# A change to a kernel

A Trainium2 kernel in raw Bass. Each change is traced through the code before it is run; then its result is given, and at the end why.

## The inputs

From the reference program:

~~~python
D_MODEL = 1024
BATCH = 1
SEQ = 1024
DEPTH = 2
DEC_BATCH = 1
DEC_SEQ = 32
PAST_LEN = 256
CHUNK = 64
HEAD_DIM = 64
SWA_HEADS = 8
SWA_KV_HEADS = 2
SWA_GROUP = SWA_HEADS // SWA_KV_HEADS
WINDOW = 128
WIN_CHUNKS = WINDOW // CHUNK
FOX_HEADS = 8
FOX_QBLK = 128
D_FF = 4 * D_MODEL
ROPE_THETA = 10000.0
EPS = 1e-6
SCALE = HEAD_DIM ** -0.5
W_QS = SWA_HEADS * HEAD_DIM
W_KS = SWA_KV_HEADS * HEAD_DIM
W_QF = FOX_HEADS * HEAD_DIM
SPLITS = tuple(np.cumsum([W_QS, W_KS, W_KS, W_QF, W_QF, W_QF]).tolist())
N_IN = SPLITS[-1] + FOX_HEADS
MIX_WIDTH = W_QS + W_QF
kernel_name = "hymba_swa_sink_fox_stream_step"
_drawn_inputs = setup_inputs
def setup_inputs(seed: int = 0) -> dict:
    key = jax.random.key(seed)
    ks = jax.random.split(key, 24)
    f32 = jnp.float32
    keep = min(WINDOW, PAST_LEN)
    nrm = lambda k, shape, s=1.0: (jax.random.normal(k, shape, f32) * s).astype(f32)
    return {
        "x_prompt": nrm(ks[0], (BATCH, SEQ, D_MODEL)),
        "x_sample": nrm(ks[1], (DEC_BATCH, DEC_SEQ, D_MODEL)),
        "c_prompt": nrm(ks[2], (BATCH, D_MODEL)),
        "c_sample": nrm(ks[3], (DEC_BATCH, D_MODEL)),
        "cache_swa_k": nrm(ks[4], (DEPTH, DEC_BATCH, keep, SWA_KV_HEADS, HEAD_DIM)),
        "cache_swa_v": nrm(ks[5], (DEPTH, DEC_BATCH, keep, SWA_KV_HEADS, HEAD_DIM)),
        "cache_fox_k": nrm(ks[6], (DEPTH, DEC_BATCH, PAST_LEN, FOX_HEADS, HEAD_DIM)),
        "cache_fox_v": nrm(ks[7], (DEPTH, DEC_BATCH, PAST_LEN, FOX_HEADS, HEAD_DIM)),
        "cache_fox_logf": jax.nn.log_sigmoid(nrm(ks[8], (DEPTH, DEC_BATCH, PAST_LEN, FOX_HEADS)) + 2.0),
        "w_in": nrm(ks[9], (DEPTH, D_MODEL, N_IN), D_MODEL ** -0.5),
        "b_forget": 2.0 + nrm(ks[10], (DEPTH, FOX_HEADS), 0.5),
        "sinks": nrm(ks[11], (DEPTH, SWA_HEADS), 0.5),
        "w_out": nrm(ks[12], (DEPTH, MIX_WIDTH, D_MODEL), MIX_WIDTH ** -0.5),
        "w_up": nrm(ks[13], (DEPTH, D_MODEL, D_FF), D_MODEL ** -0.5),
        "w_down": nrm(ks[14], (DEPTH, D_FF, D_MODEL), D_FF ** -0.5),
        "w_ada": nrm(ks[15], (DEPTH, D_MODEL, 6 * D_MODEL), D_MODEL ** -0.5),
        "b_ada": nrm(ks[16], (DEPTH, 6 * D_MODEL), 0.01),
        "g_pre_mix": 1.0 + nrm(ks[17], (DEPTH, D_MODEL), 0.05),
        "g_post_mix": 1.0 + nrm(ks[18], (DEPTH, D_MODEL), 0.05),
        "g_pre_mlp": 1.0 + nrm(ks[19], (DEPTH, D_MODEL), 0.05),
        "g_post_mlp": 1.0 + nrm(ks[20], (DEPTH, D_MODEL), 0.05),
    }
def setup_inputs(seed=0):
    import zlib
    import numpy as np
    out = dict(_drawn_inputs(seed))
    spreads = {}
    factors = {'sinks': 8.0, 'b_ada': 2.828}
    for name, (base, spread) in spreads.items():
        noise = np.random.default_rng([zlib.crc32(name.encode()), seed]).standard_normal(out[name].shape)
        drawn = base * np.exp(spread * noise) if base else spread * noise
        out[name] = __import__('jax').numpy.asarray(drawn.astype(out[name].dtype))
    for name, factor in factors.items():
        out[name] = (out[name] * factor).astype(out[name].dtype)
    return out
~~~

## The kernel

This version passes the check below. Parts that the changes do not touch are left out, as marked.

~~~python
from contextlib import ExitStack
import numpy as np
import concourse.bass as bass
from concourse import mybir
ALU = mybir.AluOpType
ACT = mybir.ActivationFunctionType
AX = mybir.AxisListType
F32 = mybir.dt.float32
F32R = mybir.dt.float32r
BF16 = mybir.dt.bfloat16
P = 128
D = 1024
KT = D // P
SEQ, NEW = 1024, 32
TOK = SEQ + NEW
NCH = 3
CH = TOK // NCH
TT = SEQ // P
# ... lines 19 to 21 left out
HD = 64
NH_S, NKV, NH_F = 8, 2, 8
PAST, WIN = 256, 128
N_IN = 2312
SCALE = HD ** -0.5
EPS = 1e-6
NEG = -1e30
C_QS, C_KS, C_QF, C_KF, C_VF = 0, 512, 768, 1280, 1792
D_FF = 4 * D
HG = 4
# ... lines 32 to 35 left out
N_TM, N_FM, N_WO, N_MLP = 5, 4, 4, 4
# ... lines 37 to 39 left out
TM_COLS = [(C_KS, 256), (C_QS, 256), (C_QS + 256, 256), (C_VF, 256), (C_VF + 256, 264)]
SLOTW = KT * 264
FOX_ORDER = [6, 7, 4, 5, 2, 3, 0, 1]
# ... lines 43 to 49 left out
def build(nc, a):
    ctx = ExitStack()
    with ctx:
# ... lines 53 to 57 left out
        FM = KT * TOK * 4
        hh = at("hh", [P, KT, TOK], F32R, 0)
        hl = at("hl", [P, KT, TOK], F32R, FM)
# ... lines 61 to 75 left out
        qf = at("qf", [P, 4, TOK], F32, o + 25728)
        kf = at("kf", [P, 4, TOK], F32, o + 42624)
        vf = at("vf", [P, TT + 1, 512], F32, o + 59520)
# ... lines 79 to 90 left out
        pbuf = [at(f"pbuf{i}", [P, SEQ], F32, sz + i * 4096) for i in range(2)]
# ... lines 92 to 98 left out
        fvh = at("fvh", [P, TT, 192], F32R, o)
        fvl = at("fvl", [P, TT, 192], F32R, o + 6144)
        q1 = [at("q1a", [P, SEQ], F32R, o + 12288), at("q1b", [P, SEQ], F32R, dz)]
        q2 = [at("q2a", [P, SEQ], F32R, o + 16384), at("q2b", [P, SEQ], F32R, dz + 4096)]
        k1 = [at("k1a", [P, SEQ], F32R, o + 20480), at("k1b", [P, SEQ], F32R, dz + 8192)]
        k2 = [at("k2a", [P, SEQ], F32R, dz + 12288), at("k2b", [P, SEQ], F32R, dz + 16384)]
        pth = [at(f"pth{i}", [P, 8 - 2 * i, 256], F32R, dz + 20480 + i * 16384) for i in range(2)]
        ptl = [at(f"ptl{i}", [P, 8 - 2 * i, 256], F32R, dz + 28672 + i * 14336) for i in range(2)]
# ... lines 107 to 127 left out
        ident = small("ident", [P, P], F32)
        onesd = small("onesd", [P, P], F32)
        tri = small("tri", [P, P], F32)
        cb = small("cb", [P, 512], BF16)
        identb = cb[:, 0:P]
        causb = cb[:, P:2 * P]
        winb = cb[:, 2 * P:4 * P]
        zerob = small("zerob", [P, P], BF16)
# ... lines 136 to 153 left out
        st = small("st", [P, 4, 20], F32)
# ... lines 155 to 160 left out
        ps = nc.alloc_psum_tensor("ps", [P, 8, 512], F32)
        xd = nc.dram_tensor("x_kept", [P, KT, TOK], F32, kind="Internal").ap()
        fd = nc.dram_tensor("f_rows", [NH_F, 2, SEQ], F32, kind="Internal").ap()
        S = {}
        def sm(name):
            if name not in S:
                S[name] = sem(name)
            return S[name]
# ... lines 169 to 205 left out
        NBT = [1 if FOX_ORDER[e % 8] < 4 else 2 for e in range(16)]
        BT = [sum(NBT[:e]) for e in range(17)]
        block = ctx.enter_context(nc.Block())
        @block.sync
        def _(sp):
# ... lines 211 to 224 left out
            with sp.Fori(0, DEPTH) as l:
# ... lines 226 to 250 left out
                for n in range(N_TM + N_FM):
                    c0, w = TM_COLS[n] if n < N_TM else ((C_QF, 256), (C_QF + 256, 256), (C_KF, 256), (C_KF + 256, 256))[n - N_TM]
# ... lines 253 to 261 left out
                sp.dma_start(a["p_fox_v"][l1, :, :].rearrange("l (i p) n -> p (l i) n", p=P), vf[:, 0:TT, :]).then_inc(sm("out_v"), 16)
                sp.dma_start(a["s_fox_v"][l1, :, :].rearrange("l p n -> (l p) n"), vf[NEWP:P, TT, :]).then_inc(sm("out_v"), 16)
# ... lines 264 to 278 left out
                        sp.dma_start(a["s_fox_k"][l1, :, :].rearrange("l p n -> (l p) n"), ko[i % 2][NEWP:P, :]).then_inc(sm(f"ko_out{i % 2}"), 16)
                sp.wait_ge(sm("f_lo"), 2 * (l + 1))
                sp.dma_start(fd, frow[:, :, :].bitcast(F32)).then_inc(sm("f_kept"), 16)
                for b in range(2, 16):
# ... lines 283 to 294 stand in the diff
                    sp.dma_start(t[:, :, :], c_[l1, :, :].rearrange("l (c p) n -> p (l c) n", p=P)).then_inc(sm("cache_in"), 16)
                for d in range(2):
                    sp.dma_start(cks[:, :, d, :], a["cache_swa_k"][l1, :, :].rearrange("l p (g e) -> (l p) g e", g=NKV)).then_inc(sm("cache_in"), 16)
                sp.dma_start(cvs[:, :], a["cache_swa_v"][l1, :, :].rearrange("l p n -> (l p) n")).then_inc(sm("cache_in"), 16)
                wait_apart(sp, ("const_in", 64), ("fo_lo", (l + 1) * 8))
# ... lines 300 to 307 left out
                def load_mlp(m, b):
                    if b < 2:
                        src = a["w_up"][l1, :, bass.ds((m * 2 + b) * 256, 256)].rearrange("l (k p) n -> p (l k) n", p=P)
                    else:
                        src = a["w_down"][l1, bass.ds(m * HG * P, HG * P), (b - 2) * 512:(b - 1) * 512].rearrange("l (k p) n -> p (l k) n", p=P)
                    load_w(l, W_MLP0 + b, src, l * NW + W_MLP0 + m * 4 + b)
# ... lines 314 to 366 left out
        def _(act):
            def copy(out, in_, **kw):
                return act.activation(out, in_, ACT.Copy, **kw)
# ... lines 370 to 415 left out
            with act.Fori(0, DEPTH) as l:
# ... lines 417 to 429 left out
                for q, it in enumerate(PJ):
                    if it[0] == "t":
# ... lines 432 to 443 left out
                        if u < 3:
# ... lines 445 to 447 left out
                            src = ps[:, 4 + nr % 2, 0:n_ * P].rearrange("p (t n) -> p t n", t=n_)[:, :, w0:w1]
# ... lines 449 to 484 left out
                def k_hi(g):
                    r = slice(64 * g, 64 * g + 64)
                    copy(sk1[g][0:64, :], ks[r, 0:SEQ]).then_inc(sm("sk_hi"), 1)
                    copy(sk1[g][64:128, :], ks[r, 0:SEQ]).then_inc(sm("sk_hi"), 1)
                def v_hi(g):
# ... lines 490 to 492 left out
                    src = vs[:, 0:TT, None, 64 * g:64 * g + 64].broadcast_to([P, TT, 2, 64])
                    copy(dst, src).then_inc(sm("sv_hi"), 1)
                def q_hi(w):
                    g, i = w // 8, w % 8
                    if w >= 2:
                        act.wait_ge(sm("s_mm"), l * 16 + w - 1)
                    for d in range(2):
                        r = slice(64 * d, 64 * d + 64)
                        copy(sq1[w % 2][r, d:4:2, :], qs[r, 2 * g:2 * g + 2, i * P:(i + 1) * P], scale=SCALE).then_inc(sm("sq_hi"), 1)
                def expo(w):
                    W = P if w % 8 == 0 else 256
                    s4 = st[:, w % 4, :]
                    act.wait_ge(sm("s_mn"), l * 16 + w + 1)
                    if w >= 2:
                        act.wait_ge(sm("st_mm"), l * 16 + w - 1)
                    else:
                        act.wait_ge(sm("f_kept"), (l + 1) * 16)
                    for x in range(4):
                        ins = act.activation(pbuf[w % 2][:, x * W:(x + 1) * W],
                                             ps[:, 2 * (w % 2) + x // 2, (x % 2) * 256:(x % 2) * 256 + W], ACT.Exp,
                                             bias=s4[:, 4 + x:5 + x], accum_out=s4[:, 8 + x:9 + x])
                    ins.then_inc(sm("s_exp"), 1)
                    act.wait_ge(sm("s_smx"), l * 16 + w + 1)
                    act.activation(s4[:, 12:16], s4[:, 12:16], ACT.Exp).then_inc(sm("s_es"), 1)
                def pt_hi(w):
                    nk = 1 if w % 8 == 0 else 2
                    act.wait_ge(sm("st_mm"), l * 16 + w + 1)
                    if w >= 2:
                        act.wait_ge(sm("so_mm"), l * 16 + w - 1)
                    copy(spth[w % 2][:, 0:nk, :, :],
                         ps[:, 4:4 + nk, :].rearrange("p k (h n) -> p k h n", h=4)).then_inc(sm("st_hi"), 1)
                def o_hi(w):
                    g, i = w // 8, w % 8
                    act.wait_ge(sm("so_mm"), l * 16 + w + 1)
                    copy(hh[:, 2 * g:2 * g + 2, i * P:(i + 1) * P],
# ... lines 528 to 542 stand in the diff
                        k_hi(1)
                    if w == 8:
# ... lines 545 to 601 stand in the diff
                    copy(kft[:, :, c * P:(c + 1) * P], ps[:, c, :].rearrange("p (t n) -> p t n", t=4))
                copy(kft[:, :, PAST:], kf[:, :, SEQ:TOK])
                copy(kst[:, :, 0:WIN], ps[:, 2, 0:256].rearrange("p (g n) -> p g n", g=2))
                for g in range(2):
                    for d in range(2):
                        copy(kst[64 * d:64 * d + 64, g, WIN:], ks_new[64 * g:64 * g + 64, :])
                copy(fs[:, :], ps[0:NH_F, 3, 0:PAST + NEW])
                copy(fsn[:, :], ps[0:NH_F, 3, 0:PAST + NEW], scale=-1.0).then_inc(sm("ck_ev"), 1)
                copy(aqs[:, 0:4, :], qs_new[:, :, :], scale=SCALE).then_inc(sm("aq_ok"), 1)
                copy(aqs[:, 4:8, :], qf[:, :, SEQ:TOK], scale=SCALE).then_inc(sm("aq_ok"), 1)
                for w in range(4):
                    W = WIN + NEW if w < 2 else PAST + NEW
                    s4 = st[:, w, :]
# ... lines 615 to 617 left out
                    act.activation(ap[:, 0:W], ps[:, w % 2, 0:W], ACT.Exp, bias=s4[:, 1:2], accum_out=s4[:, 2:3]).then_inc(sm("a_exp"), 1)
                    if w < 2:
                        act.wait_ge(sm("a_smx"), l * 2 + w + 1)
                        act.activation(s4[:, 3:4], s4[:, 3:4], ACT.Exp).then_inc(sm("a_es"), 1)
# ... lines 622 to 626 left out
                    if w % 2:
                        act.wait_ge(sm("ao_mm"), l * 4 + w + 1)
                        t0 = 0 if w < 2 else 4
                        copy(hh[:, t0:t0 + 4, SEQ:TOK], ps[:, 3, 0:P].rearrange("p (t n) -> p t n", t=4)).then_inc(sm("ao_hi"), 1)
                    if w < 2:
                        split_hi(l, W_WO0 + w)
                for r in range(2):
                    for q in range(12):
# ... lines 635 to 638 left out
                        copy(y[:, r * 4 + b * 2 + j, c * CH:(c + 1) * CH], ps[:, q % 4, 0:CH]).then_inc(sm("y_ev"), 1)
# ... lines 640 to 701 left out
        def _(dve):
# ... lines 703 to 754 left out
            with dve.Fori(0, DEPTH) as l:
# ... lines 756 to 780 left out
                for q, it in enumerate(PJ):
# ... lines 782 to 788 left out
                    if u < 3:
                        nh = 2 if u == 0 else 4
                        src = ps[:, b, 0:nh * HD].rearrange("p (h s f) -> p h s f", h=nh, s=2)
                        t1 = rt1[:, 0:nh * HD].rearrange("p (h s f) -> p h s f", h=nh, s=2)
# ... lines 793 to 839 left out
                def v_lo(g):
                    dve.wait_ge(sm("sv_hi"), l * 2 + g + 1)
                    half = lambda t: t[:, :, :].rearrange("p t (a n) -> p t a n", n=64)[:, :, 0:3:2, :]
                    dve.tensor_tensor(half(svl), vs[:, 0:TT, None, 64 * g:64 * g + 64].broadcast_to([P, TT, 2, 64]),
                                      half(svh).bitcast(F32), ALU.subtract).then_inc(sm("sv_lo"), 1)
                def q_lo(w):
                    g, i = w // 8, w % 8
                    for d in range(2):
                        r, ro_ = slice(64 * d, 64 * d + 64), slice(64 - 64 * d, 128 - 64 * d)
                        dve.wait_ge(sm("sq_hi"), l * 32 + 2 * w + d + 1)
                        ins = dve.scalar_tensor_tensor(out=sq1[w % 2][ro_, d:4:2, :], in0=qs[r, 2 * g:2 * g + 2, i * P:(i + 1) * P], scalar=SCALE,
                                                       in1=sq1[w % 2][r, d:4:2, :].bitcast(F32), op0=ALU.mult, op1=ALU.subtract)
                    ins.then_inc(sm("sq_lo"), 1)
                def row_max(w):
                    g = w // 8
                    W = P if w % 8 == 0 else 256
                    s4 = st[:, w % 4, :]
                    b = 2 * (w % 2)
                    dve.wait_ge(sm("s_mm"), l * 16 + w + 1)
                    dve.tensor_reduce(s4[:, 0:4], ps[:, b:b + 2, :].rearrange("p b (h n) -> p (b h) n", h=2)[:, :, 0:W], AX.X, ALU.max,
                                      negate=True).then_inc(sm("s_nm"), 1)
                    dve.wait_ge(sm("s_nm"), l * 16 + w + 1)
                    dve.tensor_tensor(s4[:, 4:8], s4[:, 0:4], nsnk[:, 4 * g:4 * g + 4], ALU.min).then_inc(sm("s_mn"), 1)
                    dve.wait_ge(sm("s_mn"), l * 16 + w + 1)
                    dve.tensor_tensor(s4[:, 12:16], s4[:, 4:8], snk[:, 4 * g:4 * g + 4], ALU.add).then_inc(sm("s_smx"), 1)
                def normalize(w):
                    W = P if w % 8 == 0 else 256
                    s4 = st[:, w % 4, :]
                    dve.wait_ge(sm("s_exp"), l * 16 + w + 1)
                    dve.wait_ge(sm("s_es"), l * 16 + w + 1)
                    dve.tensor_tensor(s4[:, 16:20], s4[:, 8:12], s4[:, 12:16], ALU.add).then_inc(sm("s_den"), 1)
                    dve.wait_ge(sm("s_den"), l * 16 + w + 1)
                    dve.reciprocal(s4[:, 16:20], s4[:, 16:20]).then_inc(sm("s_rd"), 1)
                    dve.wait_ge(sm("s_rd"), l * 16 + w + 1)
                    pv = pbuf[w % 2][:, 0:4 * W].rearrange("p (h n) -> p h n", h=4)
                    dve.tensor_tensor(pv, pv, s4[:, 16:20][:, :, None].broadcast_to([P, 4, W]), ALU.mult).then_inc(sm("s_norm"), 1)
                def pt_lo(w):
                    nk = 1 if w % 8 == 0 else 2
                    dve.wait_ge(sm("st_hi"), l * 16 + w + 1)
                    dve.tensor_tensor(sptl[w % 2][:, 0:nk, :, :].rearrange("p k h n -> p k (h n)"), ps[:, 4:4 + nk, :],
                                      spth[w % 2][:, 0:nk, :, :].rearrange("p k h n -> p k (h n)").bitcast(F32), ALU.subtract).then_inc(sm("st_lo"), 1)
                def o_lo(w):
                    g, i = w // 8, w % 8
                    dve.wait_ge(sm("so_hi"), l * 16 + w + 1)
                    j = 2 * (N_ADA1 + w)
                    dve.tensor_tensor(mod[:, j:j + 2, :], ps[:, 6 + w % 2, 256:260].rearrange("p (j s) -> p j s", s=2),
                                      vt[:, j:j + 2][:, :, None].broadcast_to([P, 2, 2]), ALU.add).then_inc(sm("ada_ev"), 1)
                    dve.tensor_tensor(hl[:, 2 * g:2 * g + 2, i * P:(i + 1) * P], ps[:, 6 + w % 2, 0:256].rearrange("p (t n) -> p t n", t=2),
# ... lines 888 to 904 stand in the diff
                        k_lo(1)
                    if w == 8:
# ... lines 907 to 969 stand in the diff
                    dve.wait_ge(sm("a_mm"), l * 4 + w + 1)
                    if w < 2:
                        dve.tensor_reduce(s4[:, 0:1], ps[:, w % 2, 0:W], AX.X, ALU.max, negate=True).then_inc(sm("a_nm"), 1)
                        dve.wait_ge(sm("a_nm"), l * 2 + w + 1)
                        dve.tensor_tensor(s4[:, 1:2], s4[:, 0:1], ssnk[:, 1, w:w + 1], ALU.min).then_inc(sm("a_mn"), 1)
                        dve.wait_ge(sm("a_mn"), l * 4 + w + 1)
                        dve.tensor_tensor(s4[:, 3:4], s4[:, 1:2], ssnk[:, 0, w:w + 1], ALU.add).then_inc(sm("a_smx"), 1)
                        dve.wait_ge(sm("a_es"), l * 2 + w + 1)
                        dve.wait_ge(sm("a_exp"), l * 4 + w + 1)
                        dve.tensor_tensor(s4[:, 4:5], s4[:, 2:3], s4[:, 3:4], ALU.add).then_inc(sm("a_den"), 1)
                        dve.wait_ge(sm("a_den"), l * 2 + w + 1)
                        dve.reciprocal(s4[:, 5:6], s4[:, 4:5]).then_inc(sm("a_rd"), 1)
                    else:
                        dve.tensor_reduce(s4[:, 1:2], ps[:, w % 2, 0:W], AX.X, ALU.max, negate=True).then_inc(sm("a_mn"), 1)
                        dve.wait_ge(sm("a_exp"), l * 4 + w + 1)
                        dve.reciprocal(s4[:, 5:6], s4[:, 2:3]).then_inc(sm("a_rd"), 1)
                    dve.wait_ge(sm("a_rd"), l * 4 + w + 1)
                    dve.tensor_scalar(ap[:, 0:W], ap[:, 0:W], s4[:, 5:6], None, ALU.mult).then_inc(sm("a_norm"), 1)
                    if w in (1, 2):
                        split_lo(l, W_WO0 + w - 1)
                    if w % 2:
                        t0 = 0 if w < 2 else 4
                        dve.wait_ge(sm("ao_hi"), 2 * l + w // 2 + 1)
                        dve.tensor_tensor(hl[:, t0:t0 + 4, SEQ:TOK], ps[:, 3, 0:P].rearrange("p (t n) -> p t n", t=4),
                                          hh[:, t0:t0 + 4, SEQ:TOK].bitcast(F32), ALU.subtract).then_inc(sm("ao_lo"), 1)
# ... lines 995 to 1045 left out
        def _(pe):
# ... lines 1047 to 1079 left out
            with pe.Fori(0, DEPTH) as l:
# ... lines 1081 to 1100 left out
                for q, it in enumerate(PJ):
# ... lines 1102 to 1113 left out
                    if it[0] == "t":
# ... lines 1115 to 1124 left out
                        last = i == TT
                    else:
# ... lines 1127 to 1133 left out
                        last = j == 1 and c == NCH - 1
# ... lines 1135 to 1156 left out
                def scores(w):
                    g, i = w // 8, w % 8
                    W = P if i == 0 else 256
                    k0 = 0 if i == 0 else (i - 1) * P
# ... lines 1161 to 1164 left out
                    for bb in range(2):
                        bank = 2 * (w % 2) + bb
# ... lines 1167 to 1176 left out
                def p_transposes(w):
                    W = P if w % 8 == 0 else 256
                    pe.wait_ge(sm("s_norm"), l * 16 + w + 1)
                    pe.wait_ge(sm("st_lo"), l * 16 + w)
                    for kb in range(W // P):
                        for hd in range(4):
                            ins = pe.transpose(ps[:, 4 + kb, hd * P:(hd + 1) * P], pbuf[w % 2][:, hd * W + kb * P:hd * W + (kb + 1) * P], ident[:, :])
                    ins.then_inc(sm("st_mm"), 1)
                def products(w):
# ... lines 1186 to 1193 left out
                    todo = [(kb, d) for kb in range(len(kbs)) for d in range(2)]
                    for x, (kb, d) in enumerate(todo):
                        vsl = slice(64 * d, 64 * d + P)
                        out = ps[:, 6 + w % 2, 0:256]
                        ins = three(out, svh[:, kbs[kb], vsl], svl[:, kbs[kb], vsl],
                                    spth[w % 2][:, kb, 2 * d:2 * d + 2, :], sptl[w % 2][:, kb, 2 * d:2 * d + 2, :], x, len(todo))
                    ins.then_inc(sm("so_mm"), 1)
                pe.wait_ge(sm("sz_ok"), 2 * (l + 1))
# ... lines 1202 to 1267 stand in the diff
                pe.wait_ge(sm("fo_lo"), (l + 1) * 8)
                for c in range(2):
                    for t in range(4):
                        pe.transpose(ps[:, c, t * P:(t + 1) * P], ckf[:, c, t * P:(t + 1) * P], ident[:, :])
                for g in range(2):
                    pe.transpose(ps[:, 2, g * P:(g + 1) * P], cks[:, g, :, :].rearrange("p d e -> p (d e)"), ident[:, :])
                pe.matmul(ps[0:NH_F, 3, 0:P], lc[:, 0, :], tri[:, :], start=True, stop=False, skip_group_check=True)
                pe.matmul(ps[0:NH_F, 3, P:2 * P], lc[:, 1, :], tri[:, :], start=False, stop=False, skip_group_check=True)
                pe.matmul(ps[0:NH_F, 3, P:2 * P], lcs[:, 0, :], onesd[:, :], start=False, stop=False, skip_group_check=True)
                pe.matmul(ps[0:NH_F, 3, 2 * P:2 * P + NEW], logf[NEWP:P, TT, :], tri[NEWP:P, NEWP:P], start=False, stop=False, skip_group_check=True)
                pe.matmul(ps[0:NH_F, 3, 2 * P:2 * P + NEW], lcs[:, 1, :], onesd[:, 0:NEW], start=False, stop=True,
                          skip_group_check=True).then_inc(sm("ck_tr"), 1)
                for w in range(4):
# ... lines 1281 to 1286 left out
                    for hd in range(4):
                        h = 4 * (w % 2) + hd
                        r = slice(64 * (h % 2), 64 * (h % 2) + 64)
# ... lines 1290 to 1393 left out
def constants():
# ... lines 1395 to 1399 left out
    half = HD // 2
# ... lines 1401 to 1415 left out
    ins = {
        "x_prompt": A(x_prompt).reshape(SEQ, D), "x_sample": A(x_sample).reshape(NEW, D),
        "c_rows": np.concatenate([A(c_prompt).reshape(KT, P), A(c_sample).reshape(KT, P)]),
        "cache_swa_k": A(cache_swa_k).reshape(DEPTH, WIN, P), "cache_swa_v": A(cache_swa_v).reshape(DEPTH, WIN, P),
        "cache_fox_k": A(cache_fox_k).reshape(DEPTH, PAST, 512), "cache_fox_v": A(cache_fox_v).reshape(DEPTH, PAST, 512),
        "cache_fox_logf": A(cache_fox_logf).reshape(DEPTH, PAST, NH_F),
# ... lines 1422 to 1446 left out
~~~

## The check

Each version is built for the chip and then run in the instruction-level simulator with its race detector on. The run must end, and the outputs must be finite and agree with the reference within bounds. A version can fail by a data race, a semaphore race, a deadlock, NaN or inf, wrong values, a read of memory that it has not written, or a refusal by the build. The simulator fills memory that was never written with NaN and refuses most reads of bytes that still belong to an earlier tile.

## Change 1, to the kernel above

~~~diff
--- before.py
+++ after.py
@@ -283,12 +283,16 @@
                     wait_apart(sp, ("cb_ok", 1), ("ada_mm", l * N_ADA + N_ADA1 + b - 1))
                     load_ada(b)
                 wait_apart(sp, ("const_in", 64), ("f_kept", (l + 1) * 16), ("fz_ok", 5 * (l + 1)))
-                with sp.Fori(0, 4) as t:
+                def load_rows(t, h):
+                    row = fd[bass.ds(t * 2 + h, 1), :, :].rearrange("h s n -> (h s) n")
+                    sp.dma_start(k2[h][64:66, :].bitcast(F32), row).then_inc(sm(f"frow_in{h}"), 16)
+                    sp.dma_start(q2[h][66:68, :].bitcast(F32), row).then_inc(sm(f"frow_in{h}"), 16)
+                load_rows(0, 0)
+                load_rows(0, 1)
+                with sp.Fori(1, 4) as t:
                     for h in range(2):
-                        sp.wait_ge(sm("fs_mm"), (l * 4 + t) * 16)
-                        row = fd[bass.ds(t * 2 + h, 1), :, :].rearrange("h s n -> (h s) n")
-                        sp.dma_start(k2[h][64:66, :].bitcast(F32), row).then_inc(sm(f"frow_in{h}"), 16)
-                        sp.dma_start(q2[h][66:68, :].bitcast(F32), row).then_inc(sm(f"frow_in{h}"), 16)
+                        sp.wait_ge(sm("fs_mm"), (l * 4 + t) * 16 - 8 + 8 * h)
+                        load_rows(t, h)
                 sp.wait_ge(sm("pv_mm"), (l + 1) * 4 * 8)
                 cs = (a["cache_fox_k"], a["cache_fox_v"])
                 for t, c_ in zip((ckf, cvf), cs):
@@ -528,15 +532,17 @@
                          ps[:, 6 + w % 2, 0:256].rearrange("p (t n) -> p t n", t=2)).then_inc(sm("so_hi"), 1)
                 act.wait_ge(sm("w_used"), l * NW + W_WO0)
                 k_hi(0)
-                for w in range(-2, 17):
-                    if 0 <= w + 2 < 16:
-                        q_hi(w + 2)
+                q_hi(0)
+                q_hi(1)
+                for w in range(-1, 18):
                     if 0 <= w + 1 < 16:
                         expo(w + 1)
                     if 0 <= w < 16:
                         pt_hi(w)
-                    if 0 <= w - 1 < 16:
-                        o_hi(w - 1)
+                    if 0 <= w - 2 < 16:
+                        o_hi(w - 2)
+                    if 2 <= w + 3 < 16:
+                        q_hi(w + 3)
                     if w == -1:
                         v_hi(0)
                     if w == 0:
@@ -545,57 +551,74 @@
                         v_hi(1)
                 act.wait_ge(sm("so_lo"), (l + 1) * 16)
                 act.wait_ge(sm("fz_ok"), 5 * (l + 1))
-                with act.Fori(0, 4) as t:
+                def stack_hi(t, h, part, first=False):
+                    pr = l * 4 + t
+                    r = slice(64 * h, 64 * h + 64)
+                    t1 = bass.ds(t, 1)
+                    act.wait_ge(sm("fs_mm"), pr * 16 if h or first else pr * 16 - 8)
+                    if part == 0:
+                        src = qf[r, t1, 0:SEQ].rearrange("p t n -> p (t n)")
+                        copy(q1[h][r, :], src, scale=SCALE).then_inc(sm("fq_hi"), 1)
+                        copy(q2[h][0:64, :], src, scale=SCALE).then_inc(sm("fq_hi"), 1)
+                    else:
+                        src = kf[r, t1, 0:SEQ].rearrange("p t n -> p (t n)")
+                        copy(k1[h][0:64, :], src).then_inc(sm("fq_hi"), 1)
+                        copy(k1[h][64:128, :], src).then_inc(sm("fq_hi"), 1)
+                def expo(t, e, first=False):
+                    pr = l * 4 + t
+                    i = FOX_ORDER[e % 8]
+                    n, nb = (i + 1) * P, (1 if i < 4 else 2)
+                    s4 = st[:, e % 4, :]
+                    act.wait_ge(sm("fs_nm"), pr * 16 + e + 1)
+                    before = BT[e - 1] if e >= 1 else 0 if first else BT[15] - 24
+                    act.wait_ge(sm("ft_mm"), pr * 24 + before)
+                    act.activation(pbuf[e % 2][:, 0:n].rearrange("p (c n) -> p c n", c=nb),
+                                   ps[:, 2 * (e % 2):2 * (e % 2) + nb, 0:n // nb], ACT.Exp,
+                                   bias=s4[:, 0:1], accum_out=s4[:, 1:2]).then_inc(sm("fs_exp"), 1)
+                def o_hi(t, b):
+                    act.wait_ge(sm("pv_mm"), (l * 4 + t) * 8 + (6, 8)[b])
+                    c0 = (512, 0)[b]
+                    copy(hh[:, bass.ds(t + 4, 1), c0:c0 + 512].rearrange("p t n -> p (t n)"),
+                         ps[:, 6 + b, :]).then_inc(sm("fo_hi"), 1)
+                def fox_pair(t, first, last):
                     pr = act.snap(l * 4 + t)
-                    def stacks_hi(h):
-                        r = slice(64 * h, 64 * h + 64)
-                        t1 = bass.ds(t, 1)
-                        qsrc = qf[r, t1, 0:SEQ].rearrange("p t n -> p (t n)")
-                        ksrc = kf[r, t1, 0:SEQ].rearrange("p t n -> p (t n)")
-                        act.wait_ge(sm("fs_mm"), pr * 16)
-                        copy(q1[h][r, :], qsrc, scale=SCALE).then_inc(sm("fq_hi"), 1)
-                        copy(q2[h][0:64, :], qsrc, scale=SCALE).then_inc(sm("fq_hi"), 1)
-                        copy(k1[h][0:64, :], ksrc).then_inc(sm("fq_hi"), 1)
-                        copy(k1[h][64:128, :], ksrc).then_inc(sm("fq_hi"), 1)
-                    def expo(e):
-                        i = FOX_ORDER[e % 8]
-                        n, nb = (i + 1) * P, (1 if i < 4 else 2)
-                        s4 = st[:, e % 4, :]
-                        act.wait_ge(sm("fs_nm"), pr * 16 + e + 1)
-                        act.wait_ge(sm("ft_mm"), pr * 24 + BT[max(0, e - 1)])
-                        act.activation(pbuf[e % 2][:, 0:n].rearrange("p (c n) -> p c n", c=nb),
-                                       ps[:, 2 * (e % 2):2 * (e % 2) + nb, 0:n // nb], ACT.Exp,
-                                       bias=s4[:, 0:1], accum_out=s4[:, 1:2]).then_inc(sm("fs_exp"), 1)
                     def pt_hi(e):
                         i = FOX_ORDER[e % 8]
                         jb = (e // 2) % 2
-                        act.wait_ge(sm("pv_mm"), pr * 8 + max(0, e // 2 - 1))
+                        act.wait_ge(sm("pv_mm"), pr * 8 + (max(0, e // 2 - 1) if first else e // 2 - 1))
                         for bb in range(NBT[e]):
                             g = BT[e] + bb
                             k0, k1_ = 4 * bb, min(4 * bb + 4, i + 1)
                             act.wait_ge(sm("ft_mm"), pr * 24 + g + 1)
                             copy(pth[jb][:, k0:k1_, (i % 2) * P:(i % 2 + 1) * P],
                                  ps[:, 4 + g % 2, 0:(k1_ - k0) * P].rearrange("p (k n) -> p k n", n=P)).then_inc(sm("ft_hi"), 1)
-                    def o_hi(b):
-                        act.wait_ge(sm("pv_mm"), pr * 8 + (6, 8)[b])
-                        c0 = (512, 0)[b]
-                        copy(hh[:, bass.ds(t + 4, 1), c0:c0 + 512].rearrange("p t n -> p (t n)"),
-                             ps[:, 6 + b, :]).then_inc(sm("fo_hi"), 1)
-                    stacks_hi(0)
-                    act.wait_ge(sm("pv_mm"), pr * 8)
-                    vdst = fvh[:, :, :].rearrange("p t (a n) -> p t a n", n=64)[:, :, 0:3:2, :]
-                    vsrc = vf[:, 0:TT, bass.ds(t * P, P)].rearrange("p t (a n) -> p t a n", n=64)
-                    copy(vdst, vsrc).then_inc(sm("fv_hi"), 1)
-                    for e in range(-1, 16):
-                        if e + 1 < 16:
-                            expo(e + 1)
+                    for e in range(16):
+                        if e < 15:
+                            expo(t, e + 1)
+                        elif not last:
+                            expo(t + 1, 0)
+                        pt_hi(e)
+                        if e < 2:
+                            stack_hi(t, 1, e)
                         if e == 1:
-                            stacks_hi(1)
-                        if e >= 0:
-                            pt_hi(e)
+                            act.wait_ge(sm("pv_mm"), pr * 8)
+                            vdst = fvh[:, :, :].rearrange("p t (a n) -> p t a n", n=64)[:, :, 0:3:2, :]
+                            vsrc = vf[:, 0:TT, bass.ds(t * P, P)].rearrange("p t (a n) -> p t a n", n=64)
+                            copy(vdst, vsrc).then_inc(sm("fv_hi"), 1)
+                            if not first:
+                                o_hi(t - 1, 1)
+                        if e in (8, 9) and not last:
+                            stack_hi(t + 1, 0, e - 8)
                         if e == 13:
-                            o_hi(0)
-                    o_hi(1)
+                            o_hi(t, 0)
+                stack_hi(0, 0, 0, True)
+                stack_hi(0, 0, 1, True)
+                expo(0, 0, True)
+                fox_pair(0, True, False)
+                with act.Fori(1, 3) as t:
+                    fox_pair(t, False, False)
+                fox_pair(3, False, True)
+                o_hi(3, 1)
                 act.wait_ge(sm("ck_tr"), l + 1)
                 act.wait_ge(sm("new_kept"), 3 * (l + 1))
                 for c in range(2):
@@ -888,17 +911,19 @@
                                       hh[:, 2 * g:2 * g + 2, i * P:(i + 1) * P].bitcast(F32), ALU.subtract).then_inc(sm("so_lo"), 1)
                 dve.wait_ge(sm("nsnk_ok"), l + 1)
                 k_lo(0)
-                for w in range(-2, 17):
-                    if 0 <= w + 2 < 16:
-                        q_lo(w + 2)
+                q_lo(0)
+                q_lo(1)
+                for w in range(-1, 18):
                     if 0 <= w + 1 < 16:
                         row_max(w + 1)
-                    if 0 <= w < 16:
-                        pt_lo(w)
                     if 0 <= w - 1 < 16:
-                        o_lo(w - 1)
+                        pt_lo(w - 1)
                     if 0 <= w + 1 < 16:
                         normalize(w + 1)
+                    if 0 <= w - 2 < 16:
+                        o_lo(w - 2)
+                    if 2 <= w + 3 < 16:
+                        q_lo(w + 3)
                     if w == -1:
                         v_lo(0)
                     if w == 0:
@@ -907,63 +932,87 @@
                         v_lo(1)
                 dve.wait_ge(sm("ada_ev"), (l + 1) * 17)
                 coefs([1, 2, 3])
-                with dve.Fori(0, 4) as t:
-                    pr = dve.snap(l * 4 + t)
-                    def stacks_lo(h):
-                        r, ro_ = slice(64 * h, 64 * h + 64), slice(64 - 64 * h, 128 - 64 * h)
-                        t1 = bass.ds(t, 1)
-                        dve.wait_ge(sm("fq_hi"), pr * 8 + 4 * h + 4)
+                def stack_lo(t, h, part):
+                    pr = l * 4 + t
+                    r, ro_ = slice(64 * h, 64 * h + 64), slice(64 - 64 * h, 128 - 64 * h)
+                    t1 = bass.ds(t, 1)
+                    dve.wait_ge(sm("fq_hi"), pr * 8 + 4 * h + 2 * part + 2)
+                    if part == 0:
                         dve.scalar_tensor_tensor(out=q1[h][ro_, :], in0=qf[r, t1, 0:SEQ].rearrange("p t n -> p (t n)"), scalar=SCALE,
                                                  in1=q1[h][r, :].bitcast(F32), op0=ALU.mult, op1=ALU.subtract).then_inc(sm("fq_lo"), 1)
+                    else:
                         dve.tensor_tensor(k2[h][0:64, :], kf[r, t1, 0:SEQ].rearrange("p t n -> p (t n)"), k1[h][r, :].bitcast(F32),
                                           ALU.subtract).then_inc(sm("fq_lo"), 1)
-                    def row_max(e):
-                        i = FOX_ORDER[e % 8]
-                        n, nb = (i + 1) * P, (1 if i < 4 else 2)
-                        b = 2 * (e % 2)
-                        dve.wait_ge(sm("fs_mm"), pr * 16 + e + 1)
-                        dve.tensor_reduce(st[:, e % 4, 0:1], ps[:, b:b + nb, 0:n // nb], AX.XY, ALU.max, negate=True).then_inc(sm("fs_nm"), 1)
-                    def normalize(e):
-                        i = FOX_ORDER[e % 8]
-                        n = (i + 1) * P
-                        s4 = st[:, e % 4, :]
-                        dve.wait_ge(sm("fs_exp"), pr * 16 + e + 1)
-                        dve.reciprocal(s4[:, 2:3], s4[:, 1:2]).then_inc(sm("fs_rd"), 1)
-                        dve.wait_ge(sm("fs_rd"), pr * 16 + e + 1)
-                        dve.tensor_scalar(pbuf[e % 2][:, 0:n], pbuf[e % 2][:, 0:n], s4[:, 2:3], None, ALU.mult).then_inc(sm("fs_norm"), 1)
-                    def pt_lo(e):
-                        i = FOX_ORDER[e % 8]
-                        jb = (e // 2) % 2
-                        for bb in range(NBT[e]):
-                            g = BT[e] + bb
-                            k0, k1_ = 4 * bb, min(4 * bb + 4, i + 1)
-                            dve.wait_ge(sm("ft_hi"), pr * 24 + g + 1)
-                            dve.tensor_tensor(ptl[jb][:, k0:k1_, (i % 2) * P:(i % 2 + 1) * P],
-                                              ps[:, 4 + g % 2, 0:(k1_ - k0) * P].rearrange("p (k n) -> p k n", n=P),
-                                              pth[jb][:, k0:k1_, (i % 2) * P:(i % 2 + 1) * P].bitcast(F32), ALU.subtract).then_inc(sm("ft_lo"), 1)
-                    def o_lo(b):
-                        dve.wait_ge(sm("fo_hi"), pr * 2 + b + 1)
-                        c0 = (512, 0)[b]
-                        t4 = bass.ds(t + 4, 1)
-                        dve.tensor_tensor(hl[:, t4, c0:c0 + 512].rearrange("p t n -> p (t n)"), ps[:, 6 + b, :],
-                                          hh[:, t4, c0:c0 + 512].rearrange("p t n -> p (t n)").bitcast(F32), ALU.subtract).then_inc(sm("fo_lo"), 1)
-                    stacks_lo(0)
-                    dve.wait_ge(sm("fv_hi"), pr + 1)
-                    half = lambda t_: t_[:, :, :].rearrange("p t (a n) -> p t a n", n=64)[:, :, 0:3:2, :]
-                    dve.tensor_tensor(half(fvl), vf[:, 0:TT, bass.ds(t * P, P)].rearrange("p t (a n) -> p t a n", n=64),
-                                      half(fvh).bitcast(F32), ALU.subtract).then_inc(sm("fv_lo"), 1)
-                    for e in range(-1, 16):
-                        if e + 1 < 16:
-                            row_max(e + 1)
+                def row_max(t, e):
+                    pr = l * 4 + t
+                    i = FOX_ORDER[e % 8]
+                    n, nb = (i + 1) * P, (1 if i < 4 else 2)
+                    b = 2 * (e % 2)
+                    dve.wait_ge(sm("fs_mm"), pr * 16 + e + 1)
+                    dve.tensor_reduce(st[:, e % 4, 0:1], ps[:, b:b + nb, 0:n // nb], AX.XY, ALU.max, negate=True).then_inc(sm("fs_nm"), 1)
+                def normalize(t, e):
+                    pr = l * 4 + t
+                    i = FOX_ORDER[e % 8]
+                    n = (i + 1) * P
+                    s4 = st[:, e % 4, :]
+                    dve.wait_ge(sm("fs_exp"), pr * 16 + e + 1)
+                    dve.reciprocal(s4[:, 2:3], s4[:, 1:2]).then_inc(sm("fs_rd"), 1)
+                    dve.wait_ge(sm("fs_rd"), pr * 16 + e + 1)
+                    dve.tensor_scalar(pbuf[e % 2][:, 0:n], pbuf[e % 2][:, 0:n], s4[:, 2:3], None, ALU.mult).then_inc(sm("fs_norm"), 1)
+                def pt_lo(t, e):
+                    pr = l * 4 + t
+                    i = FOX_ORDER[e % 8]
+                    jb = (e // 2) % 2
+                    for bb in range(NBT[e]):
+                        g = BT[e] + bb
+                        k0, k1_ = 4 * bb, min(4 * bb + 4, i + 1)
+                        dve.wait_ge(sm("ft_hi"), pr * 24 + g + 1)
+                        dve.tensor_tensor(ptl[jb][:, k0:k1_, (i % 2) * P:(i % 2 + 1) * P],
+                                          ps[:, 4 + g % 2, 0:(k1_ - k0) * P].rearrange("p (k n) -> p k n", n=P),
+                                          pth[jb][:, k0:k1_, (i % 2) * P:(i % 2 + 1) * P].bitcast(F32), ALU.subtract).then_inc(sm("ft_lo"), 1)
+                def o_lo(t, b):
+                    dve.wait_ge(sm("fo_hi"), (l * 4 + t) * 2 + b + 1)
+                    c0 = (512, 0)[b]
+                    t4 = bass.ds(t + 4, 1)
+                    dve.tensor_tensor(hl[:, t4, c0:c0 + 512].rearrange("p t n -> p (t n)"), ps[:, 6 + b, :],
+                                      hh[:, t4, c0:c0 + 512].rearrange("p t n -> p (t n)").bitcast(F32), ALU.subtract).then_inc(sm("fo_lo"), 1)
+                def fox_pair(t, first, last):
+                    for e in range(16):
+                        if e < 15:
+                            row_max(t, e + 1)
+                        elif not last:
+                            row_max(t + 1, 0)
+                        if e >= 1:
+                            pt_lo(t, e - 1)
+                        elif not first:
+                            pt_lo(t - 1, 15)
+                        if e < 15:
+                            normalize(t, e + 1)
+                        elif not last:
+                            normalize(t + 1, 0)
+                        if e < 2:
+                            stack_lo(t, 1, e)
                         if e == 1:
-                            stacks_lo(1)
-                        if e >= 0:
-                            pt_lo(e)
-                        if e + 1 < 16:
-                            normalize(e + 1)
+                            dve.wait_ge(sm("fv_hi"), l * 4 + t + 1)
+                            half = lambda t_: t_[:, :, :].rearrange("p t (a n) -> p t a n", n=64)[:, :, 0:3:2, :]
+                            dve.tensor_tensor(half(fvl), vf[:, 0:TT, bass.ds(t * P, P)].rearrange("p t (a n) -> p t a n", n=64),
+                                              half(fvh).bitcast(F32), ALU.subtract).then_inc(sm("fv_lo"), 1)
+                            if not first:
+                                o_lo(t - 1, 1)
+                        if e in (9, 10) and not last:
+                            stack_lo(t + 1, 0, e - 9)
                         if e == 13:
-                            o_lo(0)
-                    o_lo(1)
+                            o_lo(t, 0)
+                stack_lo(0, 0, 0)
+                stack_lo(0, 0, 1)
+                row_max(0, 0)
+                normalize(0, 0)
+                fox_pair(0, True, False)
+                with dve.Fori(1, 3) as t:
+                    fox_pair(t, False, False)
+                fox_pair(3, False, True)
+                pt_lo(3, 15)
+                o_lo(3, 1)
                 for w in range(4):
                     W = WIN + NEW if w < 2 else PAST + NEW
                     s4 = st[:, w, :]
@@ -1202,66 +1251,76 @@
                 pe.wait_ge(sm("f_lo"), 2 * (l + 1))
                 pe.wait_ge(sm("ko_ev"), (l + 1) * (TT + 1))
                 pe.wait_ge(sm("rtr_ev"), (l + 1) * NR)
-                for w in range(-1, 17):
-                    if 0 <= w + 1 < 16:
-                        scores(w + 1)
+                for w in range(-2, 17):
+                    if 0 <= w + 2 < 16:
+                        scores(w + 2)
                     if 0 <= w < 16:
                         p_transposes(w)
                     if 0 <= w - 1 < 16:
                         products(w - 1)
                 wait_apart(pe, ("zero_ok", 1), ("so_lo", (l + 1) * 16), ("fz_ok", 5 * (l + 1)))
-                with pe.Fori(0, 4) as t:
-                    pr = pe.snap(l * 4 + t)
-                    def scores(e):
-                        h, i = e // 8, FOX_ORDER[e % 8]
-                        n, nb = (i + 1) * P, (1 if i < 4 else 2)
-                        w = n // nb
-                        if e % 8 == 0:
-                            pe.wait_ge(sm("fq_lo"), pr * 4 + 2 * h + 2)
-                            pe.wait_ge(sm(f"frow_in{h}"), (pr + 1) * 32)
-                        pe.wait_ge(sm("fs_exp"), pr * 16 + max(0, e - 1))
-                        qb = slice(i * P, (i + 1) * P)
-                        for c in range(nb):
-                            out = ps[:, 2 * (e % 2) + c, 0:w]
-                            pe.matmul(out, q1[h][:, qb], k1[h][:, c * w:(c + 1) * w], start=True, stop=False)
-                            ins = pe.matmul(out, q2[h][0:68, qb], k2[h][0:68, c * w:(c + 1) * w], start=False, stop=(c < nb - 1))
-                        ins = pe.matmul(ps[:, 2 * (e % 2) + nb - 1, w - P:w], identb, causb, start=False, stop=True)
-                        ins.then_inc(sm("fs_mm"), 1)
-                    def p_transposes(e):
-                        i = FOX_ORDER[e % 8]
-                        pe.wait_ge(sm("fs_norm"), pr * 16 + e + 1)
-                        for bb in range(NBT[e]):
-                            g = BT[e] + bb
-                            pe.wait_ge(sm("ft_lo"), pr * 24 + max(0, g - 1))
-                            k0, k1_ = 4 * bb, min(4 * bb + 4, i + 1)
-                            for kb in range(k0, k1_):
-                                ins = pe.transpose(ps[:, 4 + g % 2, (kb - k0) * P:(kb - k0 + 1) * P], pbuf[e % 2][:, kb * P:(kb + 1) * P], ident[:, :])
-                            ins.then_inc(sm("ft_mm"), 1)
-                    def products(jj):
-                        h, J, jb = jj // 4, 3 - jj % 4, jj % 2
-                        bank, half = (6, J - 2) if J >= 2 else (7, J)
-                        if h == 0 and J in (3, 1):
-                            pe.wait_ge(sm("fo_lo"), pr * 2)
-                            pe.matmul(ps[:, bank, :], zerob[:, :], cb[:, :], start=True, stop=False, skip_group_check=True)
-                        pe.wait_ge(sm("ft_lo"), pr * 24 + BT[2 * jj + 2])
-                        if jj == 0:
-                            pe.wait_ge(sm("fv_lo"), pr + 1)
-                        vsl = slice(64 * h, 64 * h + P)
-                        for kb in range(2 * J + 2):
-                            q0 = P if kb == 2 * J + 1 else 0
-                            out = ps[:, bank, half * 256 + q0:half * 256 + 256]
-                            mh, ml = pth[jb][:, kb, q0:256], ptl[jb][:, kb, q0:256]
-                            for wv, mv in ((fvh, mh), (fvh, ml), (fvl, mh)):
-                                ins = pe.matmul(out, wv[:, kb, vsl], mv, start=False, stop=(kb == 2 * J + 1 and wv is fvl), skip_group_check=True)
-                        ins.then_inc(sm("pv_mm"), 1)
-                    for e in range(-1, 16):
-                        if e + 1 < 16:
-                            scores(e + 1)
-                        if e >= 0:
-                            p_transposes(e)
-                        if e >= 2 and e % 2 == 0:
-                            products(e // 2 - 1)
-                    products(7)
+                def scores(t, e, first=False):
+                    pr = l * 4 + t
+                    h, i = e // 8, FOX_ORDER[e % 8]
+                    n, nb = (i + 1) * P, (1 if i < 4 else 2)
+                    w = n // nb
+                    if e % 8 == 0:
+                        pe.wait_ge(sm("fq_lo"), pr * 4 + 2 * h + 2)
+                        pe.wait_ge(sm(f"frow_in{h}"), (pr + 1) * 32)
+                    pe.wait_ge(sm("fs_exp"), pr * 16 + (max(0, e - 1) if first else e - 1))
+                    qb = slice(i * P, (i + 1) * P)
+                    for c in range(nb):
+                        out = ps[:, 2 * (e % 2) + c, 0:w]
+                        pe.matmul(out, q1[h][:, qb], k1[h][:, c * w:(c + 1) * w], start=True, stop=False)
+                        pe.matmul(out, q2[h][0:68, qb], k2[h][0:68, c * w:(c + 1) * w], start=False, stop=(c < nb - 1))
+                    pe.matmul(ps[:, 2 * (e % 2) + nb - 1, w - P:w], identb, causb, start=False, stop=True).then_inc(sm("fs_mm"), 1)
+                def p_transposes(t, e, first):
+                    pr = l * 4 + t
+                    i = FOX_ORDER[e % 8]
+                    pe.wait_ge(sm("fs_norm"), pr * 16 + e + 1)
+                    for bb in range(NBT[e]):
+                        g = BT[e] + bb
+                        pe.wait_ge(sm("ft_lo"), pr * 24 + (max(0, g - 1) if first else g - 1))
+                        k0, k1_ = 4 * bb, min(4 * bb + 4, i + 1)
+                        for kb in range(k0, k1_):
+                            ins = pe.transpose(ps[:, 4 + g % 2, (kb - k0) * P:(kb - k0 + 1) * P], pbuf[e % 2][:, kb * P:(kb + 1) * P], ident[:, :])
+                        ins.then_inc(sm("ft_mm"), 1)
+                def products(t, jj):
+                    pr = l * 4 + t
+                    h, J, jb = jj // 4, 3 - jj % 4, jj % 2
+                    bank, half = (6, J - 2) if J >= 2 else (7, J)
+                    if h == 0 and J in (3, 1):
+                        pe.wait_ge(sm("fo_lo"), pr * 2)
+                        pe.matmul(ps[:, bank, :], zerob[:, :], cb[:, :], start=True, stop=False, skip_group_check=True)
+                    pe.wait_ge(sm("ft_lo"), pr * 24 + BT[2 * jj + 2])
+                    if jj == 0:
+                        pe.wait_ge(sm("fv_lo"), pr + 1)
+                    vsl = slice(64 * h, 64 * h + P)
+                    for kb in range(2 * J + 2):
+                        q0 = P if kb == 2 * J + 1 else 0
+                        out = ps[:, bank, half * 256 + q0:half * 256 + 256]
+                        mh, ml = pth[jb][:, kb, q0:256], ptl[jb][:, kb, q0:256]
+                        for wv, mv in ((fvh, mh), (fvh, ml), (fvl, mh)):
+                            ins = pe.matmul(out, wv[:, kb, vsl], mv, start=False, stop=(kb == 2 * J + 1 and wv is fvl), skip_group_check=True)
+                    ins.then_inc(sm("pv_mm"), 1)
+                def fox_pair(t, first, last):
+                    for e in range(16):
+                        if e < 14:
+                            scores(t, e + 2)
+                        elif not last:
+                            scores(t + 1, e - 14)
+                        p_transposes(t, e, first)
+                        if e % 2 == 0 and e >= 2:
+                            products(t, e // 2 - 1)
+                        elif e == 0 and not first:
+                            products(t - 1, 7)
+                scores(0, 0, True)
+                scores(0, 1, True)
+                fox_pair(0, True, False)
+                with pe.Fori(1, 3) as t:
+                    fox_pair(t, False, False)
+                fox_pair(3, False, True)
+                products(3, 7)
                 pe.wait_ge(sm("cache_in"), (l + 1) * 80)
                 pe.wait_ge(sm("lcs_ok"), 2 * (l + 1))
                 pe.wait_ge(sm("ft_lo"), (l + 1) * 96)
~~~

### Trace

1. The hunks in order.
 - SP: row loads for `t=0` are issued without an `fs_mm` wait. Later loads wait `(l*4+t)*16 - 8 + 8*h`. Touches `k2/q2` rows 64:68, `frow_in0/1`.
 - ACT sliding window: `o_hi` moves to `w-2`, `q_hi` to `w+3`, loop end to 18. Touches `sq1`, `hh`, banks 6/7.
 - ACT forget attention: pairs are peeled (0, loop 1..2, 3). The next pair's head-0 stack is built at `e` 8, 9; `expo` runs into the next pair; `o_hi(t-1,1)` is deferred.
 - DVE sliding window: `pt_lo` at `w-1`, `o_lo` at `w-2`, `q_lo` at `w+3`.
 - DVE forget attention: the matching skew, `pt_lo` one step late.
 - PE: `scores` two ahead in both parts; `products(t-1,7)` moves into the next pair.

2. SP. Can `load_rows(0,h)` at `l=1` overwrite rows still being read in layer 0? SP itself passed `sp.wait_ge(sm("pv_mm"), (l + 1) * 4 * 8)` = 32 in layer 0. The last `products` follows all of that layer's scores, and the skill page on TensorE gives matmuls program order. For `t=1`, `l=0`: h=0 waits `fs_mm` 8 (scores 0..7, the users of `k2[0]`), h=1 waits 16. For `t=3`: 40 and 48. `frow_in0` reaches 64 only after scores(0,0) has passed its wait of 32, so no wait can be met by the next pair's increments. Closed.

3. Sliding window, orders. At trip `w`:
 - PE: scores(w+2), pT(w), products(w-1).
 - ACT: expo(w+1), pt_hi(w), o_hi(w-2), q_hi(w+3).
 - DVE: row_max(w+1), pt_lo(w-1), normalize(w+1), o_lo(w-2), q_lo(w+3).

 First trips: scores(0) and (1) need q_lo(0), (1), issued before the loops. At `w=-1`, q_hi(2) waits `s_mm >= 1`, which scores(0) gives. Middle, `w=5`: pT(5) waits `s_norm` 6 (DVE trip 4) and `st_lo` 5, meaning pt_lo(4), which DVE issues in trip 5 after row_max(6). row_max(6) needs scores(6) of PE trip 4. pt_lo(4) needs pt_hi(4) of ACT trip 4. No circle. Last: products(15) at PE trip 16, o_hi(15) and o_lo(15) at trip 17.

4. Sliding window, storage.
 - `sq1[w%2]`: q_hi(W) waits `s_mm >= W-1`, so scores(W-2) is done. q_lo follows `sq_hi`.
 - `pbuf`: expo(W) waits `st_mm` W-1, so pT(W-2) is done.
 - `st[:, w%4]`: row_max(w+1) reuses the slot of w-3, normalized earlier.
 - Banks 4/5: pT(w) waits `st_lo` for w-1. `spth`: pt_hi(w) waits `so_mm` w-1.

 The hidden waits in `scores` and `products` must cover banks 0..3 (exp of w-2) and 6/7 (`so_lo`). Those calls kept their bodies, so index-based waits move with them.

5. What did the moved `o_hi` order? Formerly at `w == 8`, o_hi(7) waited `so_mm` 8 just before `v_hi(1)` rewrites `svh`. Now only o_hi(6), `so_mm` 7, stands there, while products(7) still reads `svh`. Does `v_hi` wait by itself? Three lines of its body (490 to 492) are left out. They hold the definition of `dst` and room for more, but whether they hold a wait is not printed. If a wait for products(7) is there, it can be met: PE trip 8 needs DVE trip 8's pt_lo(7), which does not wait on v_hi(1). This stays open, without a fault shown.

6. Forget attention, counts. `NBT` is 2,2,2,2,1,1,1,1 twice, so `BT[8]=12`, `BT[15]=23`, `BT[16]=24`.
 - expo(t,0), not first: `ft_mm >= pr*24 - 1`, so the previous pT(14), the last reader of `pbuf[0]`, is done. expo(t,1): `pr*24`, previous pT(15).
 - scores(t+1,0): `fs_exp >= pr'*16 - 1`, previous exp 14, banks 0/1. scores(t+1,1): previous exp 15, banks 2/3.
 - pT(t,0) at g=0: `ft_lo >= pr*24-1`, previous g=22; g=1 needs previous g=23. The parity continues because 24 is even.
 - pt_hi(t,0): `pv_mm >= pr*8-1`, products(6) done on `pth[0]`; e=2 needs products(7) on `pth[1]`.

 All agree.

7. The early stacks. stack_hi(t+1,0) waits `fs_mm >= (pr+1)*16-8`, so scores 0..7, the only head-0 scores, are finished; head 1 waits `pr*16`. `fq_hi` order on ACT is (0,0), (0,1), (1,0), (1,1). stack_lo waits `pr*8+4*h+2*part+2`: for (1,0), 10 and 12; for (1,1), 14 and 16. Part 0 reads `q1[h][r]`, written by the first two copies; part 1 reads `k1[h][r]`, written by the next two. Does DVE writing `k2[0][0:64]` race scores? `fq_hi` is behind ACT's `fs_mm` wait, so no.

8. Forget attention, circles. At pair t, e=0: PE issues scores(2), pT(0), products(t-1,7). The last needs `ft_lo` from pt_lo(t-1,15), issued by DVE at e=0 after row_max(1). pt_lo needs pt_hi(15) of ACT's previous pair. At e=1 ACT waits `pv_mm >= pr*8`, given by that product, then rewrites `fvh` and runs o_hi(t-1,1). DVE at e=1 writes `fvl` and runs o_lo(t-1,1). products(t,0) at PE e=2 needs `fv_lo` pr+1, `fo_lo` pr*2 and `ft_lo` BT[2], from DVE e=2's pt_lo(1). row_max(3) before it needs only scores(3) of PE e=1. No circle.
 At e=13, o_hi(t,0) needs products(5), issued at PE e=12. At e=15, expo(t+1,0) needs row_max(t+1,0), whose scores are issued at PE e=14 with `fq_lo` from DVE e=9, 10. Also met.

9. PSUM banks. The Trainium skill on PSUM makes any two engines on one bank and quadrant at once an error, two readers included. Banks 0..3: expo waits `fs_nm`; the next scores wait `fs_exp`. Banks 4/5: ft_mm, ft_hi, ft_lo chain them. Bank 6: o_hi(t,0) runs after products(5), and products 6, 7 use bank 7. Bank 7: o_hi and o_lo of t-1 finish before products(t,0), since its wait is `fo_lo >= pr*2`. Clean.

10. Ends and names. Pair 3 passes `last=True`, then ACT `o_hi(3,1)`, DVE `pt_lo(3,15)` and `o_lo(3,1)`, PE `products(3,7)`. Totals per layer: `ft_lo` 96, `fo_lo` 8, `pv_mm` 32, as later waits expect. In the loop `t` is 1..2, so `t+1 <= 3` and `t-1+4 >= 4` are in bounds. `expo`, `o_hi`, `scores` and `row_max` are rebound only after their sliding-window calls. Operands keep engines, dtypes and partitions: `kf[r]` and `k1[h][r]` start in one quadrant.

11. Forecast: every printed count closes. The riskiest new access is the early rewrite of head 0's `q1/k1/k2` during head 1's scores, closed by `act.wait_ge(sm("fs_mm"), pr * 16 if h or first else pr * 16 - 8)`. The remaining doubt is the unprinted wait in `v_hi`, where a race on `svh` would be the failure. A pass is expected.

Verdict before the run: it passes the check (chance of passing: 82 in 100).

### Result

The version passed the check.

## Why change 1 passed

A near version deadlocked:

~~~text
DeadlockException: Deadlock detected!
simulate(): machine quiescent with 16 timeline(s) still parked — deadlock:
  Core 0: PE waits for ACT, ACT waits for PE.
  The program has branches, so an instruction said to be still to come may never run.
  Core 0: PE is stuck at I-9613 (Matmult, kernel.py:1276): fs_exp (Sem191) is 10 and must be >= 11. ACT I-1913 (Activation, kernel.py:575) adds 1 on each pass of its loop, and ACT is stuck in that loop at I-2041; 47 more instructions would add to it.
  Core 0: ACT is stu
~~~

From that version to this one:

~~~diff
--- before.py
+++ after.py
@@ -552,9 +552,9 @@
                 act.wait_ge(sm("so_lo"), (l + 1) * 16)
                 act.wait_ge(sm("fz_ok"), 5 * (l + 1))
-                def stack_hi(t, h, part):
+                def stack_hi(t, h, part, first=False):
                     pr = l * 4 + t
                     r = slice(64 * h, 64 * h + 64)
                     t1 = bass.ds(t, 1)
-                    act.wait_ge(sm("fs_mm"), pr * 16 if h or fox_first else pr * 16 - 8)
+                    act.wait_ge(sm("fs_mm"), pr * 16 if h or first else pr * 16 - 8)
                     if part == 0:
                         src = qf[r, t1, 0:SEQ].rearrange("p t n -> p (t n)")
@@ -565,5 +565,5 @@
                         copy(k1[h][0:64, :], src).then_inc(sm("fq_hi"), 1)
                         copy(k1[h][64:128, :], src).then_inc(sm("fq_hi"), 1)
-                def expo(t, e):
+                def expo(t, e, first=False):
                     pr = l * 4 + t
                     i = FOX_ORDER[e % 8]
@@ -571,5 +571,5 @@
                     s4 = st[:, e % 4, :]
                     act.wait_ge(sm("fs_nm"), pr * 16 + e + 1)
-                    before = BT[e - 1] if e >= 1 else 0 if fox_first else BT[15] - 24
+                    before = BT[e - 1] if e >= 1 else 0 if first else BT[15] - 24
                     act.wait_ge(sm("ft_mm"), pr * 24 + before)
                     act.activation(pbuf[e % 2][:, 0:n].rearrange("p (c n) -> p c n", c=nb),
@@ -612,10 +612,8 @@
                         if e == 13:
                             o_hi(t, 0)
-                fox_first = True
-                stack_hi(0, 0, 0)
-                stack_hi(0, 0, 1)
-                expo(0, 0)
+                stack_hi(0, 0, 0, True)
+                stack_hi(0, 0, 1, True)
+                expo(0, 0, True)
                 fox_pair(0, True, False)
-                fox_first = False
                 with act.Fori(1, 3) as t:
                     fox_pair(t, False, False)
~~~

The easiest place to break is `stack_hi(t + 1, 0, e - 8)`, queued on ACT inside `fox_pair` at `e` 8 and 9. There the wait is `pr * 16 - 8` with the next pair's `pr`. For t+1 = 1, l = 0 that is 8: scores 0..7, the only scores that read head 0's stacks, are done, and ACT need not wait for scores that depend on its later exponentials. Head 1 keeps `pr * 16`, by then complete.

The near version held `fox_first = True` through `fox_pair(0, True, False)`, so the same call waited for 16. ACT had then issued `expo` 0..9, hence `fs_exp` 10. PE, at `scores(0, 12)`, waits for 12 - 1 = 11, the stop the message prints; `fs_mm` could reach only 12. The exponential that would add the eleventh stands behind ACT's wait. That I-2041 is this wait is likely, since the message is cut before naming it. Now `first` is passed only by the two `stack_hi` calls and the `expo` before the pair, so head 0's calls inside use -8.

The flag also turned `expo(1, 0)`'s threshold from 23 to 24, stricter but not the printed stop; that alone was not run.

The rule comes from the code: a queue's wait must not need work that depends on later instructions of the same queue.

On a chip. No chip run of this version is shown, and a pass in the simulator leaves that open.

The trace in hindsight. Step 7 decided it: it found the threshold `(pr+1)*16-8` sufficient for `q1/k1/k2` of head 0, and step 11 named that line. Step 8 traced the circles at `e` 0, 1, 2, 13 and 15 but did not trace ACT's wait at `e` 8 for a circle, the very place where the near version stopped; step 7's threshold, 8 for the first pair, answers it, since scores 0..7 need `fs_exp` of 6 at most, which ACT has already issued by then.

Step 4 leaned on left-out waits in `scores` and `products`, step 5 on `v_hi`. The pass settles both for the simulator's race detector only; the unseen lines stay unprinted.

To carry over. When work for the next trip is queued early inside the current trip, put numbers into each wait for both the peeled first trip and its callees: the threshold must cover every old reader, yet need nothing that depends on later instructions of the waiting queue.
